# A change to a kernel

A Trainium2 kernel in Tile. Each change is traced through the code before it is run; then its result is given, and at the end why.

## The inputs

From the reference program:

~~~python
D_MODEL = 1024
BATCH = 1
SEQ = 512
DEPTH = 2
GRID_W = 64
CTX_LEN = 256
A_HEADS = 4
A_HD = 64
A_WIDTH = A_HEADS * 2 * A_HD
B_HEADS = 8
B_HD = 64
B_WIDTH = B_HEADS * B_HD
B_DECAY_RANK = 64
B_ICL_RANK = 64
B_GATE_RANK = 128
C_WIDTH = 512
N_BRANCH = 3
IN_SIZES = (A_WIDTH, A_WIDTH, A_WIDTH,
            B_WIDTH, B_WIDTH, B_WIDTH,
            B_DECAY_RANK, B_ICL_RANK, B_GATE_RANK,
            C_WIDTH, C_WIDTH, C_WIDTH,
            N_BRANCH * D_MODEL)
N_IN = 3 * A_WIDTH + 3 * B_WIDTH + B_DECAY_RANK + B_ICL_RANK + B_GATE_RANK + 3 * C_WIDTH + N_BRANCH * D_MODEL
N_EXPERTS = 16
EXPERT_FF = 1024
CAPACITY_FACTOR = 2
ROPE_THETA = 10000.0
Q_BLOCK = 128
NORM_EPS = 1e-6
GN_EPS = 64e-5
kernel_name = "hybrid_diffusion_trunk"
~~~

The reference program's inputs, by name, type and shape:

~~~text
x: float32 [1, 512, 1024]
c: float32 [1, 1024]
ctx: float32 [1, 256, 1024]
c_ctx: float32 [1024]
norm1_g: float32 [2, 1024]
norm2_g: float32 [2, 1024]
ada_w: float32 [2, 1024, 6144]
ada_b: float32 [2, 6144]
w_in: float32 [2, 1024, 7936]
q_norm_g: float32 [2, 64]
k_norm_g: float32 [2, 64]
diff_lambda: float32 [2, 4, 64]
diff_subln_g: float32 [2, 128]
rwkv_conv_w: float32 [2, 3, 1536]
rwkv_w0: float32 [2, 2, 512]
rwkv_w_up: float32 [2, 2, 64, 512]
rwkv_a0: float32 [2, 2, 512]
rwkv_a_up: float32 [2, 2, 64, 512]
rwkv_g_up: float32 [2, 128, 512]
rwkv_k_k: float32 [2, 512]
rwkv_k_a: float32 [2, 512]
rwkv_r_k: float32 [2, 8, 64]
rwkv_ln_g: float32 [2, 512]
rwkv_ln_b: float32 [2, 512]
conv_w: float32 [2, 3, 512]
w_branch: float32 [2, 3, 512, 1024]
w_out: float32 [2, 1024, 1024]
router_w: float32 [2, 1024, 16]
exp_w1: float32 [2, 16, 1024, 1024]
exp_w3: float32 [2, 16, 1024, 1024]
exp_w2: float32 [2, 16, 1024, 1024]
~~~

## The kernel

This version passes the check below. Parts that the changes do not touch are left out, as marked.

~~~python
import math
from contextlib import ExitStack
import concourse.bass as bass
import concourse.tile as tile
from concourse import mybir
from concourse.masks import make_identity
F32 = mybir.dt.float32
F32R = mybir.dt.float32r
F16 = mybir.dt.float16
BF16 = mybir.dt.bfloat16
I32 = mybir.dt.int32
AF = mybir.ActivationFunctionType
# ... lines 13 to 16 left out
P = 128
D = 1024
KT = 8
SEQ = 512
CTX = 256
N = CTX + SEQ
NB = N // P
DEPTH = 2
NE = 16
CL = SEQ // 8
CC = CTX // 8
HD = 64
CH = 64
NCH = N // CH
# ... lines 31 to 35 left out
C_Q, C_K, C_V = 0, 512, 1024
# ... lines 37 to 51 left out
class Trunk:
# ... lines 53 to 61 left out
    def mm(self, out, lhsT, rhs, start, stop):
        return self.leg(self.nc.tensor.matmul(out, lhsT, rhs, start=start, stop=stop))
# ... lines 64 to 94 left out
    def load_w(self, src, row0, nk, col0, ncol, pool=None):
        nc, pool = self.nc, pool or self.wp
        raw = self.wp.tile([P, nk, ncol], F32, name="w_raw", tag="w_raw", bufs=self.w_bufs + 1)
# ... lines 98 to 100 left out
        hi = pool.tile([P, nk, ncol], F32R, name="w_hi", tag="w_hi", bufs=self.w_bufs)
        nc.scalar.activation(hi, raw, AF.Copy)
        lo = pool.tile([P, nk, ncol], F32R, name="w_lo", tag="w_lo", bufs=self.w_bufs)
        self.lo_eng.tensor_tensor(lo, raw, hi.bitcast(F32), ALU.subtract)
        return hi, lo
    def unit(self, col, full, use, end=None, hp=None):
        tc, hp = self.tc, self.fill_hp if hp is None else hp
        with tc.high_priority(hp):
            hi, lo = self.load_w(self.i["w_in"][self.l], 0, KT, col, P)
        yield 0.0
        pairs = ((hi, self.hhi), (hi, self.hlo), (lo, self.hhi))
        for a, n in ((CTX, SEQ), (0, CTX))[:2 if full else 1]:
            ps = self.psmm.tile([P, 512], F32, name="pw", tag=self.fl_tag, bufs=self.mm_bufs[self.fl_tag])
            for k in range(KT):
# ... lines 115 to 117 left out
                if k == KT - 1:
                    with tc.high_priority(hp):
                        use(a, n, ps[:, :n])
                yield 3 * n / 2400
        if end:
            with tc.high_priority(hp):
                end()
    def piece(self, l, g, k, t):
        nc, i, tc = self.nc, self.i, self.tc
        ws = []
        with tc.high_priority(self.fill_hp):
            if k == 0:
                t["row"] = self.ada_rows(l, g, self.rp)
            for h in range(2):
                w = self.wp.tile([P, 2, 512], F32, name="ada_w", tag="w_raw", bufs=self.w_bufs + 1)
                c0 = g * 2048 + h * 1024
                nc.sync.dma_start(w.rearrange("p a n -> p (a n)"), i["ada_w"][l, k * P:(k + 1) * P, c0:c0 + 1024])
                ws.append(w)
        yield 0.0
# ... lines 137 to 144 left out
        yield 0.9
# ... lines 146 to 183 left out
    def consts(self, ctx):
        nc, tc = self.nc, self.tc
        cp = self.cp = ctx.enter_context(tc.tile_pool(reuse_waits="tile", name="const", bufs=1))
# ... lines 187 to 199 left out
    def masks(self, mk):
# ... lines 201 to 208 left out
        same, a, b = (mk.tile([P, P], F32, name=n) for n in ("mk_s", "mk_a", "mk_b"))
# ... lines 210 to 221 left out
        for h in range(2):
            hs = slice(64 * h, 64 * h + 64)
            v.tensor_copy(self.scc[hs], self.scm[hs, :, :, hs])
        for l in range(6):
            blk(a, l + 1)
            blk(b, l)
            v.tensor_tensor(a, a, b, ALU.subtract)
# ... lines 229 to 232 left out
    def layer_params(self, l, pp, ps, tag):
# ... lines 234 to 247 left out
        pt = ps.tile([P, P], F32, name="prm_t", tag=tag)
# ... lines 249 to 255 left out
        a["c1"], a["c0"], a["c02"] = d[:, 16:20], d[:, 20:24], d[:, 24:28]
        v.tensor_copy(a["c1"], cols[:, R_KA:R_KA + 4])
        v.tensor_scalar(a["c0"], cols[:, R_KA:R_KA + 4], -1.0, 1.0, ALU.mult, ALU.add)
# ... lines 259 to 263 left out
        sc = a["msc"] = cp.tile([P, 2, 2, KT], F32, name="scl", tag="scl")
        a["s1"], a["s2"], a["sh1"], a["sh2"] = sc[:, 0], sc[:, 1], mc[:, 0], mc[:, 2]
# ... lines 266 to 288 left out
    def ada_rows(self, l, g, pool):
# ... lines 290 to 292 left out
        for j in range(4):
            c0 = g * 2048 + j * 512
            for w in range(2):
                nc.sync.dma_start(row[32 * j + w:32 * j + w + 1], self.i["ada_b"][l:l + 1, c0:c0 + 512])
        return row
    def ada(self, l, g, pool, ps, tag):
# ... lines 299 to 301 left out
        for k in range(KT):
            for h in range(2):
                w = pool.tile([P, 2, 512], F32, name="ada_w", tag="ada_w", bufs=8)
                c0 = g * 2048 + h * 1024
                nc.sync.dma_start(w.rearrange("p a n -> p (a n)"), i["ada_w"][l, k * P:(k + 1) * P, c0:c0 + 1024])
# ... lines 307 to 311 left out
    def ada_load(self, l, g, pool, tag, bufs=1):
# ... lines 313 to 316 left out
        pt = ps.tile([P, 4, P], F32, name="pac", tag=tag)
# ... lines 318 to 323 left out
    def row_bcast(self, dst, rows, c, w, ps, tag):
        for j in range(2):
# ... lines 326 to 328 left out
            self.nc.scalar.activation(dst[:, j * 512:(j + 1) * 512], pb, AF.Copy)
# ... lines 330 to 341 left out
    def norm_T(self, npool, ps, xs, seg):
# ... lines 343 to 345 left out
        for k in range(KT):
# ... lines 347 to 350 left out
            sc, sh = self.s1[:, s, k:k + 1], self.sh1[:, s, k:k + 1]
# ... lines 352 to 354 left out
            nc.scalar.activation(h, src, AF.Identity, bias=sh, scale=sc)
            if False:
                nc.scalar.activation(hi, h, AF.Copy)
            else:
                v.tensor_copy(hi, h)
            (nc.gpsimd if k % 2 == 1 else v).tensor_tensor(lo, h, hi.bitcast(F32), ALU.subtract)
# ... lines 361 to 366 left out
    def conv_evac(self, dst, j, a, n, ps):
        nc = self.nc
        w = [self.cols[:, R_CONV + 12 * t + j:R_CONV + 12 * t + j + 1] for t in range(3)]
        nc.scalar.activation(dst[:, a:a + n], ps, AF.Copy, scale=w[1])
# ... lines 371 to 386 left out
        bank = lambda n: self.psmm.tile([P, 512], F32, name=n, tag="mm", bufs=self.mm_bufs["mm"])
# ... lines 388 to 391 left out
    def lora(self, full):
        nc, rp = self.nc, self.rp
        self.wal = rp.tile([P, N], F32, name="wal", tag="wal", bufs=1)
        self.sgl = rp.tile([P, N], F32, name="sgl", tag="sgl", bufs=1)
# ... lines 396 to 404 left out
    def pair(self, p, full):
# ... lines 406 to 410 left out
        def load():
            for d in range(2):
                cs = slice(p * P, (p + 1) * P)
                nc.sync.dma_start(self.ups[0:64, d], self.i["rwkv_w_up"][self.l, d, :, cs])
                nc.sync.dma_start(self.ups[64:128, d], self.i["rwkv_a_up"][self.l, d, :, cs])
        def proj(name, col, j, whole):
            def use(a, n, ps):
                if getattr(q, name, None) is None:
                    setattr(q, name, rp.tile([P, N], F32, name="p" + name, tag="p" + name, bufs=2))
                self.conv_evac(getattr(q, name), j, a, n, ps)
            return self.unit(col + p * P, whole, use, hp=self.prep_hp)
# ... lines 422 to 444 left out
        def rows(s):
            self.need(q.u["value"])
            b0, nb = SEGB[s]
            vt = q.vt[s] = rp.tile([P, 2 * nb, HD], F32, name="vt", tag=f"vt{s}")
            self.requarter(q.v[:, b0 * P:], nb, lambda c, h: vt[64 - 64 * h:128 - 64 * h, c::2])
        def rates(s):
# ... lines 451 to 479 left out
            for d in range(2):
                o = slice(None, None, 1 - 2 * d)
                nc.gpsimd.tensor_copy(lm[:, d], D[:, d, o, 32])
                v.tensor_tensor(
                    D[:, d, o], D[:, d, o], lm[:, d, :, None].to_broadcast([P, nch, 65]), ALU.subtract
                )
                nc.gpsimd.tensor_copy(f[:, d], D[:, d, o, 64 - 64 * d])
            x = slice(max(n0 - 1, 0), n0 + nch - 1)
            nc.gpsimd.tensor_tensor(q.f[:, :, x], q.f[:, :, x], q.lm[:, :, x.start + 1:x.stop + 1], ALU.add)
            nc.scalar.activation(q.f[:, :, x], q.f[:, :, x], AF.Exp, scale=S_DEC)
        def bonus(s):
            b0, nb = SEGB[s]
            a, n = b0 * P, nb * P
            if full or s:
# ... lines 494 to 499 left out
                nc.scalar.activation(
                    t, t, AF.Identity, bias=self.c02[:, p:p + 1], scale=self.c1[:, p:p + 1]
# ... lines 502 to 511 left out
    def requarter(self, src, nb, dst):
        nc = self.nc
        pt = self.psmm.tile([P, 4, P], F32, name="rq", tag="mm", bufs=self.mm_bufs["mm"])
        for b in range(nb):
            self.tr(pt[:, b], src[:, b * P:(b + 1) * P])
        for c in range(2):
            for h in range(2):
                s = pt[64 * c:64 * c + 64, :nb, 64 * h:64 * h + 64]
                if h:
                    nc.scalar.activation(dst(c, h), s, AF.Copy)
                else:
                    nc.vector.tensor_copy(dst(c, h), s)
    def window(self, q, n, emit, kb):
# ... lines 525 to 527 left out
        c0, c1 = chunks(n)
        two = lambda t: self.two(t.rearrange("p (c i) -> p c i", i=64), c0, c1)
# ... lines 530 to 543 left out
        nc.scalar.activation(
            t1, th, AF.Identity, bias=self.c0[:, p:p + 1], scale=self.c1[:, p:p + 1]
# ... lines 546 to 554 left out
        yield
# ... lines 556 to 558 left out
        for h in range(2):
            hs, ho = slice(64 * h, 64 * h + 64), slice(64 - 64 * h, 128 - 64 * h)
# ... lines 561 to 568 left out
        yield
        g.sc = rp.tile([P, 2, 2, P], F32, name="sc", tag="sc", bufs=4)
# ... lines 571 to 576 left out
        for h in range(2):
            ho = slice(64 - 64 * h, 128 - 64 * h)
            v.tensor_tensor(g.sv[ho, :, h, :nm], ps[ho, 0, :, :nm], self.scc[ho, :, :nm], ALU.mult)
        hi = lambda t: t.rearrange("p d m (h i) -> p d m h i", h=2)[:, :, :nm]
        if emit:
            hi = lambda t: t.rearrange("p d m (h i) -> p (d m) h i", h=2)
            in0 = ps[:, 1].rearrange("p d m i -> p (d m) i")[:, :, None].to_broadcast([P, 4, 2, 64])
            v.tensor_tensor(hi(g.sc), in0, hi(self.scm), ALU.mult)
        else:
            hi = lambda t: t[:, :, 0].rearrange("p d (h i) -> p d h i", h=2)
            in0 = ps[:, 1, :, 0, None].to_broadcast([P, 2, 2, 64])
            v.tensor_tensor(hi(g.sc), in0, hi(self.scm), ALU.mult)
        if n < NCH - 1:
# ... lines 590 to 595 left out
            nc.scalar.activation(g.tok[0:64], pt[0:64, :, 0::3], AF.Copy)
            nc.scalar.activation(g.tok[64:128], pt[64:128, :, 2:0:-1], AF.Copy)
        yield
# ... lines 599 to 602 left out
        nc.gpsimd.tensor_tensor(
            nb, g.sc[:, :, 0], self.ident[:, None].to_broadcast([P, 2, P]), ALU.add
        )
        x = xt = None
        for l in range(6):
# ... lines 608 to 613 left out
            if l == 0:
# ... lines 615 to 617 left out
                yield
# ... lines 619 to 623 left out
            if l < 5:
# ... lines 625 to 629 left out
                nc.scalar.activation(x, ps2, AF.Copy)
# ... lines 631 to 633 left out
            nc.scalar.activation(xt, ps, AF.Copy)
            if l < 5:
                yield
        g.xt = xt
    def value_rows(self, q, n):
        t = self.rp.tile([P, 2, 2, HD], F32, name="V", tag="V", bufs=3)
        s, z0, z1, _ = seg_chunks(n)
        for h in range(2):
            ho = slice(64 - 64 * h, 128 - 64 * h)
            self.nc.gpsimd.tensor_copy(t[ho, :, h], self.two(q.vt[s][ho], z0, z1))
        return t
    def chain(self, q, n, V, emit):
# ... lines 646 to 648 left out
        halves = [slice(0, 64), slice(64, 128)]
# ... lines 650 to 655 left out
        if n and not last:
            sf = rp.tile([P, 2, HD], F32, name="sf", tag="sf")
            fc = q.f[:, :, n - 1]
            for h, hs in enumerate(halves):
                nc.gpsimd.tensor_tensor(
                    sf[hs], V[hs, :, h], fc[hs, :, None].to_broadcast([64, 2, HD]), ALU.mult
                )
        pz = self.psz.tile([P, 2, 2, HD], F32, name="pz", tag="z")
# ... lines 664 to 669 left out
        py = self.psz.tile([P, 2, 2, HD], F32, name="py", tag="y")
        pss, yy = py[:, 0], py[:, 1]
        sa = None
        for it in range(2):
            r = rp.tile([P, 2, HD], F32R, name="zr", tag="zr", bufs=2)
            if it:
                v.tensor_tensor(r, zz, sa, ALU.subtract)
            else:
                nc.scalar.activation(r, zz, AF.Copy)
# ... lines 679 to 681 left out
            if not it:
                sa = rp.tile([P, 2, HD], F32, name="sa", tag="sa", bufs=2)
                nc.scalar.activation(sa, aa, AF.Copy)
                self.mark()
                for d in range(2):
                    self.mma(zz[:, d], g.sc[:, d, 0], sa[:, d])
# ... lines 688 to 695 left out
        if emit:
            sa = rp.tile([P, 2, HD], F32, name="sa", tag="sa", bufs=2)
            nc.scalar.activation(sa, aa, AF.Copy)
# ... lines 699 to 710 left out
        if emit:
            for d in range(2):
                self.mma(yy[:, d], g.sc[:, d, 1], sa[:, d])
# ... lines 714 to 719 left out
        if emit:
            s, z0, z1, nch = seg_chunks(n)
            if n % 4 == 0 and n < 8:
                q.y[s] = rp.tile([P, 2, nch, HD], F32, name="y", tag=f"y{s}")
            ysl = self.two(q.y[s].rearrange("p d c x -> p (d c) x"), z0, nch + z1)
            nc.scalar.activation(ysl, yy, AF.Copy)
        return out
    def readout(self, q, s):
# ... lines 728 to 733 left out
        bc = lambda t: t[:, :, :, None].to_broadcast([P, 2, nch, HD])
        v.tensor_reduce(m_, y, axis=AX.X, op=ALU.add)
        v.tensor_scalar(m_, m_, 1.0 / HD, None, ALU.mult)
        v.tensor_tensor(y, y, bc(m_), ALU.subtract)
        var = rp.tile([P, 2, nch], F32, name="var", tag=f"var{s}")
        sq = rp.tile([P, 8, HD], F32, name="ysq", tag="t512", bufs=2)
# ... lines 740 to 742 left out
        v.tensor_scalar(var, var, 1.0 / HD, GN_EPS, ALU.mult, ALU.add)
# ... lines 744 to 757 left out
    def rwkv_phase(self, full):
        nc, tc = self.nc, self.tc
        with ExitStack() as st:
            self.rp = st.enter_context(tc.tile_pool(reuse_waits="tile", name="rw", bufs=1))
# ... lines 762 to 796 left out
            def do(*fs, hp=4000):
                r = None
                with tc.high_priority(hp):
# ... lines 800 to 816 left out
            do(call(q.rates, 0), call(q.removal, 0), hp=self.prep_hp)
            ahead(0, (3,))
            do(call(q.rows, 0), hp=self.prep_hp)
            ahead(0, (6, 6, 3))
            do(call(q.rates, 1), call(q.removal, 1), call(q.rows, 1), hp=self.prep_hp)
# ... lines 822 to 824 left out
            for p, q in enumerate(pairs):
# ... lines 826 to 836 left out
                for c in range(NCH):
# ... lines 838 to 840 left out
                    s = do(lambda: self.chain(q, c, s, full or c >= 4), hp=self.hp)
# ... lines 842 to 844 left out
                    do(*when.get(c, ()), hp=self.prep_hp)
                do(call(self.readout, q, 1), hp=self.prep_hp)
# ... lines 847 to 851 left out
    hp = 9000
# ... lines 853 to 855 left out
    def conv_branch(self, p, full):
# ... lines 857 to 860 left out
        t = {}
        def first(a, n, ps):
            if "cg" not in t:
                t["cg"] = rp.tile([P, N], F32, name="cg", tag="st0")
            nc.scalar.activation(t["cg"][:, a:a + n], ps, AF.Copy)
        def second(a, n, ps):
            cg = t["cg"]
            if "y" not in t:
                t["y"] = rp.tile([P, N], F32, name="cy", tag="st1")
            y = t["y"]
            v.tensor_tensor(cg[:, a:a + n], cg[:, a:a + n], ps, ALU.mult)
            nc.scalar.activation(y[:, a:a + n], cg[:, a:a + n], AF.Copy, scale=cw[1])
            v.scalar_tensor_tensor(
                y[:, a + 1:a + n], cg[:, a:a + n - 1], cw[0], y[:, a + 1:a + n], ALU.mult, ALU.add
            )
            v.scalar_tensor_tensor(
                y[:, a:a + n - 1], cg[:, a + 1:a + n], cw[2], y[:, a:a + n - 1], ALU.mult, ALU.add
            )
        def third(a, n, ps):
            v.tensor_tensor(t["y"][:, a:a + n], t["y"][:, a:a + n], ps, ALU.mult)
        def end():
            nc.sync.dma_start(self.ycd[p][:, a0:], t["y"][:, a0:])
        return [
            self.unit(C_CG + p * P, full, first),
            self.unit(C_XV + p * P, full, second),
            self.unit(C_BG + p * P, full, third, end),
        ]
    held = (6, 3)
    def gates(self, j, branches, full):
        nc = self.nc
        a0 = 0 if full else CTX
        def one(b):
            t = {}
            def use(a, n, ps):
                if not t:
                    t["g"] = self.rp.tile([P, N], F32, name="gt", tag=f"st{b % 2}")
                nc.scalar.activation(t["g"][:, a:a + n], ps, AF.Tanh, scale=0.5)
            def end():
                nc.sync.dma_start(self.gd[b][j][:, a0:], t["g"][:, a0:])
            return self.unit(C_GATE + b * D + j * P, full, use, end)
        return [one(b) for b in branches]
    def attn_consts(self, ap):
        nc, i, l = self.nc, self.i, self.l
        v = nc.vector
        rt = ap.tile([P, 2, 4, HD], F32, name="rt")
        nc.sync.dma_start(rt, i["rope"].rearrange("t (b p) d -> p t b d", p=P))
        self.gain, self.rope = {}, {}
        for n in ("q", "k"):
            g = ap.tile([P, HD], F32, name=f"g_{n}")
            nc.sync.dma_start(g, i[f"{n}_norm_g"][l].partition_broadcast(P))
            r = ap.tile([P, 2, 4, HD], F32, name=f"r_{n}")
            v.tensor_tensor(r[:, 0], rt[:, 0], g[:, None].to_broadcast([P, 4, HD]), ALU.mult)
            for h in range(2):
                hs, ho = slice(32 * h, 32 * h + 32), slice(32 - 32 * h, 64 - 32 * h)
                v.tensor_tensor(
                    r[:, 1, :, hs], rt[:, 1, :, hs], g[:, None, ho].to_broadcast([P, 4, 32]), ALU.mult
                )
            self.gain[n], self.rope[n] = g, r
        lv = ap.tile([P, 4, HD], F32, name="lv")
        nc.sync.dma_start(lv.rearrange("p a b -> p (a b)"), i["diff_lambda"][l].rearrange("a b -> (a b)").partition_broadcast(P))
        pr = ap.tile([P, 2, HD], F32, name="lpr")
        v.tensor_tensor(pr, lv[:, 0:4:2], lv[:, 1:4:2], ALU.mult)
        e = ap.tile([P, 2], F32, name="le")
        v.tensor_reduce(e, pr, axis=AX.X, op=ALU.add)
        nc.scalar.activation(e, e, AF.Exp)
        self.nlam = ap.tile([P, 1], F32, name="nlam")
        v.tensor_tensor(self.nlam, e[:, 1:2], e[:, 0:1], ALU.subtract)
        v.tensor_scalar(self.nlam, self.nlam, -self.lam_init, None, ALU.add)
    def w_in_tm(self, col, blocks, evac):
        ws = [self.load_w(self.i["w_in"][self.l], 4 * P * j, 4, col, 256) for j in range(2)]
        for b in blocks:
            pt = self.psmm.tile([P, 512], F32, name="pt", tag="mm")[:, :256]
            ts = slice(b * P, (b + 1) * P)
            for k in range(KT):
                hi, lo = ws[k // 4]
                for n, (h, w) in enumerate(((self.hhi, hi), (self.hhi, lo), (self.hlo, hi))):
                    self.mm(pt, h[:, k, ts], w[:, k % 4], k == 0 and n == 0, k == KT - 1 and n == 2)
            evac(b, pt)
            yield
    def qk_rows(self, n, hp, blocks):
# ... lines 941 to 947 stand in the diff
            sq = ap.tile([P, 4, HD], F32, name="asq", tag="asq", bufs=2)
            nc.scalar.activation(sq, pv, AF.Square)
            nc.scalar.activation(x[:, b], pv, AF.Copy)
            v.tensor_reduce(ss[:, b], sq, axis=AX.X, op=ALU.add)
        yield from self.w_in_tm((C_Q if n == "q" else C_K) + 256 * hp, blocks, evac)
        s_ = ss[:, b0:]
        v.tensor_scalar(s_, s_, 1.0 / HD, NORM_EPS, ALU.mult, ALU.add)
        rn = self.rsqrt(ap, s_, [P, nb, 4], "ar")
        xb = x[:, b0:]
        v.tensor_tensor(xb, xb, rn[:, :, :, None].to_broadcast([P, nb, 4, HD]), ALU.mult)
        if b0 == 0:
            g = self.gain[n][:, None, None].to_broadcast([P, 2, 4, HD])
            v.tensor_tensor(x[:, 0:2], x[:, 0:2], g, ALU.mult)
        for b in range(2, NB):
            c, s = (self.rope[n][:, t, b - 2] for t in range(2))
            t = ap.tile([P, 4, HD], F32, name="rot", tag="rot", bufs=2)
            for h in range(2):
                hs, ho = slice(32 * h, 32 * h + 32), slice(32 - 32 * h, 64 - 32 * h)
                nc.gpsimd.tensor_tensor(
                    t[:, :, hs], x[:, b, :, ho], s[:, None, hs].to_broadcast([P, 4, 32]), ALU.mult
                )
            v.tensor_tensor(x[:, b], x[:, b], c[:, None].to_broadcast([P, 4, HD]), ALU.mult)
            v.tensor_tensor(x[:, b], x[:, b], t, ALU.add)
        return x
    def attention(self, full):
        nc, tc = self.nc, self.tc
        with ExitStack() as st:
            ap = self.ap = self.rp = st.enter_context(tc.tile_pool(reuse_waits="tile", name="at", bufs=1))
            self.mm_bufs, self.fl_tag = {"mm": 2}, "mm"
            self.psmm = st.enter_context(tc.tile_pool(reuse_waits="tile", name="apm", bufs=2, space=PSUM))
# ... lines 978 to 983 stand in the diff
                xk = yield from self.qk_rows("k", hp, list(range(NB)))
                xq = yield from self.qk_rows("q", hp, qb)
                xv = ap.tile([P, NB, 256], F32, name="xv", tag="xv", bufs=2)
                for h2 in range(2):
                    heads[2 * hp + h2] = {"xk": xk, "xq": xq, "xv": xv, "h2": h2, "qb": qb}
                yield from self.w_in_tm(
                    C_V + 256 * hp, range(NB), lambda b, pt: nc.scalar.activation(xv[:, b], pt, AF.Copy))
            order = qb[2:] + qb[:2] if full else qb
            for _ in rows(0):
                pass
            fill = rows(1)
            for _ in self.head_start(heads[0]):
                next(fill, None)
            seq = [(h, n, b) for h in range(4) for n, b in enumerate(order)]
            late = [u for b, j in self.late for u in self.gates(j, (b,), full)]
            late = (c for u in late for c in u)
            due, per = 0.0, self.late_per[self.l]
            def more(t):
                nonlocal due
                due += t
                while due > 0:
                    c = next(late, None)
                    if c is None:
                        break
                    due -= c
            for j in range(len(seq) + 1):
                if j < len(seq):
                    h, n, b = seq[j]
                    self.head_scores(heads[h], b)
                if j:
                    h, n, b = seq[j - 1]
                    next(fill, None)
                    if h >= self.late_from:
                        more(per if b > 1 else per / 2)
                    self.head_block(heads[h], b)
                    if n == self.at_end and h:
                        self.head_end(heads[h - 1], h - 1)
                    if n == self.at_start[h]:
                        if h == 1:
                            for _ in fill:
                                pass
                        for _ in self.head_start(heads[h + 1]):
                            if next(fill, self) is self:
                                more(per / 4)
            more(1e9)
            self.head_end(heads[3], 3)
    at_start, at_end = (0, 1, 1, 9), 0
    late_from, late_per = 1, (3.0, 3.0)
    def head_start(self, t):
        nc, ap, v = self.nc, self.ap, self.nc.vector
        qb, h2 = t["qb"], t["h2"]
        t["o"] = ap.tile([P, NB, P], F32, name="o", tag="o", bufs=2)
# ... lines 1036 to 1042 stand in the diff
                if name == "xq" and b0 < qb[0]:
                    continue
                pt = self.psmm.tile([P, 4, P], F32, name="qkt", tag="mm")
                for b in range(nb):
                    self.tr(pt[:, b], t[name][:, b0 + b, 2 * h2:2 * h2 + 2])
                pv = pt[:, :nb].rearrange("p b t -> p (b t)")
                for m in range(2):
                    r, ro = slice(64 * m, 64 * m + 64), slice(64 - 64 * m, 128 - 64 * m)
                    if name == "xk":
                        nc.scalar.activation(k2[m][r, ts], pv[r], AF.Copy)
                        v.tensor_tensor(k2[m][ro, ts], pv[r], k2[m][r, ts].bitcast(F32), ALU.subtract)
                    else:
# ... lines 1055 to 1073 stand in the diff
            sm = ap.tile([P, 1], F32, name="sm", tag="sm", bufs=4) if m else t["sum"][:, b:b + 1]
            nc.scalar.activation(pr[:, :nk], sc[:, :nk], AF.Exp, bias=mx, accum_out=sm)
            maps.append((pr, sm))
        t[b] = maps
    def head_block(self, t, b):
        nc, ap, v = self.nc, self.ap, self.nc.vector
        xv, o = t["xv"], t["o"]
        nk = CTX if b < 2 else N
        (p0, s0), (p1, s1) = t[b]
        c = ap.tile([P, 1], F32, name="c", tag="c", bufs=2)
        v.reciprocal(c, s1)
        v.scalar_tensor_tensor(c, c, s0, self.nlam, ALU.mult, ALU.mult)
        v.scalar_tensor_tensor(p0[:, :nk], p1[:, :nk], c, p0[:, :nk], ALU.mult, ALU.add)
        wT = ap.tile([P, NB, P], F32, name="wT", tag="wT", bufs=2)
        for b0, nb in ((0, 2),) if nk == CTX else ((0, 4), (4, 2)):
            pt = self.pst.tile([P, 4, P], F32, name="wt", tag="t")
            for bb in range(nb):
                self.tr(pt[:, bb], p0[:, (b0 + bb) * P:(b0 + bb + 1) * P])
            nc.scalar.copy(wT[:, b0:b0 + nb], pt[:, :nb])
        po = self.pst.tile([P, P], F32, name="po", tag="t")
        vs = slice(128 * t["h2"], 128 * t["h2"] + 128)
        for kb in range(nk // P):
            self.mm(po, wT[:, kb], xv[:, kb, vs], kb == 0, kb == nk // P - 1)
        osq = ap.tile([P, P], F32, name="osq", tag="osq")
        nc.scalar.activation(osq, po, AF.Square, accum_out=t["oss"][:, b:b + 1])
        v.tensor_copy(o[:, b], po)
    def head_end(self, t, h):
        nc, ap, v = self.nc, self.ap, self.nc.vector
        o, qb = t["o"], t["qb"]
        s_, r0 = t["oss"][:, qb[0]:], t["sum"][:, qb[0]:]
        v.reciprocal(r0, r0)
        v.tensor_tensor(s_, s_, r0, ALU.mult)
        v.scalar_tensor_tensor(s_, s_, 1.0 / P, r0, ALU.mult, ALU.mult)
        v.tensor_scalar(s_, s_, NORM_EPS, None, ALU.add)
        rn = self.rsqrt(ap, s_, [P, len(qb)], "or")
        v.tensor_tensor(rn, rn, r0, ALU.mult)
        ya = ap.tile([P, N], F32, name="ya", tag="ya")
        for b in qb:
            self.at_on.tensor_scalar(o[:, b], o[:, b], rn[:, b - qb[0]:b - qb[0] + 1], None, ALU.mult)
        for b0, nb in ((0, 2), (2, 4)):
            if b0 < qb[0]:
                continue
            pt = self.psmm.tile([P, 4, P], F32, name="ot", tag="mm")
            for bb in range(nb):
                self.tr(pt[:, bb], o[:, b0 + bb])
            nc.scalar.activation(
                ya[:, b0 * P:(b0 + nb) * P], pt[:, :nb].rearrange("p b t -> p (b t)"), AF.Copy, scale=self.subg
            )
        a0 = qb[0] * P
        nc.scalar.dma_start(self.yad[h][:, a0:], ya[:, a0:])
    def merge(self, gp, full):
        nc, tc, l = self.nc, self.tc, self.l
        v = nc.vector
        a0 = 0 if full else CTX
        segs = ((0, CTX, SEQ), (1, 0, CTX)) if full else ((0, CTX, SEQ),)
        with ExitStack() as st:
            mp = st.enter_context(tc.tile_pool(reuse_waits="tile", name="mg", bufs=1))
            self.psrt = self.rst.enter_context(
                tc.tile_pool(reuse_waits="tile", name="rtps", bufs=2, space=PSUM, side="right"))
            self.psmm = st.enter_context(tc.tile_pool(reuse_waits="tile", name="mgp", bufs=5, space=PSUM))
            self.mm_bufs = {"mm": 5}
            nt = N - a0
            tk = lambda t, a, n: t[..., a - a0:a - a0 + n]
            mt = lambda dt, n: mp.tile([P, nt], dt, name=n, tag="m", bufs=17)
            m = [mt(F32, "m") for _ in range(KT)]
            mhi, mlo = [None] * KT, [None] * KT
            branches = ((1, self.ybd), (2, self.ycd), (0, self.yad))
            order = [b for b in (2, 3, 4, 5, 0, 1) if b * P >= a0]
            with tc.tile_pool(reuse_waits="tile", name="br", bufs=2, side="right") as bp:
                for b, src in branches:
                    hl = bp.tile([P, 2, 4, nt], F32R, name="yhl", tag="hl")
                    hi, lo = hl[:, 0], hl[:, 1]
                    for p in range(4):
                        y = bp.tile([P, nt], F32, name="y", tag="y")
                        nc.sync.dma_start(y, src[p][:, a0:])
                        nc.scalar.activation(hi[:, p], y, AF.Copy)
                        v.tensor_tensor(lo[:, p], y, hi[:, p].bitcast(F32), ALU.subtract)
                    for jp in range(4):
                        wh, wl = self.load_w(self.i["w_branch"][l, b], 0, 4, jp * 256, 256)
                        for j2 in range(2):
                            j = 2 * jp + j2
                            js = slice(j2 * P, j2 * P + P)
# ... lines 1156 to 1169 left out
                            if b == 0:
                                hi_, lo_ = mhi[j], mlo[j] = mt(F32R, "mhi"), mt(F32R, "mlo")
                                nc.scalar.activation(hi_, m[j], AF.Copy)
                                v.tensor_tensor(lo_, m[j], hi_.bitcast(F32), ALU.subtract)
# ... lines 1174 to 1189 left out
            for half, blocks in ((0, lat), (1, lat), (1, ctx), (0, ctx))[:4 if full else 2]:
# ... lines 1191 to 1197 left out
                for b in blocks:
                    x = self.xs[b]
                    ts = slice(b * P - a0, b * P - a0 + P)
                    for c in ws:
                        cs = slice(c * 256, (c + 1) * 256)
                        po = self.psmm.tile([P, 256], F32, name="po", tag="mm", bufs=self.mm_bufs["mm"])
                        for k in range(KT):
                            wh, wl = ws[c][k // 4]
                            for n_, (mm_, w) in enumerate(((mhi, wh), (mhi, wl), (mlo, wh))):
                                self.mm(po, mm_[k][:, ts], w[:, k % 4], k == 0 and n_ == 0, k == KT - 1 and n_ == 2)
# ... lines 1208 to 1222 left out
    def routing(self, full):
# ... lines 1224 to 1229 left out
        pt = self.psmm.tile([P, 2, NE], F32, name="psh", tag="mm", bufs=self.mm_bufs["mm"])
# ... lines 1231 to 1237 left out
        self.lg = self.psrt.tile([P, NB, NE], F32, name="lg", tag="lg", bufs=1)
        self.lgn = self.xp.tile([P, NB, NE], F32, name="lgn", tag="lgn")
    def route(self, b, pool):
# ... lines 1241 to 1245 left out
        for j in range(2):
            pt = self.psrt.tile([P, 4, P], F32, name="pht", tag="rt")
            h = pool.tile([P, 4, P], F32, name="h2", tag="h2", bufs=2)
# ... lines 1249 to 1263 left out
    def router(self, s, mp):
# ... lines 1265 to 1271 left out
        v.tensor_tensor(a, lg, bc(mx), ALU.subtract)
# ... lines 1273 to 1276 left out
        pt = self.psrt.tile([NE, 4, P], F32, name="pat", tag="rt")
        for b in range(n):
            nc.tensor.transpose(pt[:, b], a[:, b], self.ident)
        at = mp.tile([NE, n * P], F32, name="at")
# ... lines 1281 to 1292 left out
        pt = self.psrt.tile([P, 4, NE], F32, name="ppt", tag="rt")
# ... lines 1294 to 1296 left out
    def experts(self, full):
# ... lines 1298 to 1300 left out
        blocks = list(range(B0, NB))
        streams = ((0, 2, 4), (1, 0, 2)) if full else ((0, 2, 4),)
        with ExitStack() as st:
# ... lines 1304 to 1313 left out
            ep = st.enter_context(tc.tile_pool(reuse_waits="tile", name="ex", bufs=1))
# ... lines 1315 to 1320 left out
            for b in self.xs:
                xhi[b] = ep.tile([P, D], F32R, name=f"xhi{b}")
                nc.scalar.activation(xhi[b], self.xn[b], AF.Copy)
                xlo[b] = self.xq.tile([P, D], F32R, name=f"xlo{b}", tag="xn", bufs=len(self.xs) + 1)
                (nc.gpsimd if b in (2, 3) else v).tensor_tensor(xlo[b], self.xn[b], xhi[b].bitcast(F32), ALU.subtract)
# ... lines 1326 to 1359 left out
    def gather(self, grp, full, streams, post, aff, xhi, xlo):
# ... lines 1361 to 1363 left out
        es = slice(4 * grp, 4 * grp + 4)
# ... lines 1365 to 1381 left out
        for s, b0, nb in streams:
            for k in range(KT):
                ks = slice(k * P, (k + 1) * P)
                one, cap, c0 = ((gl, CL, 0), (gc, CC, CL))[s]
# ... lines 1386 to 1389 left out
                nc.scalar.activation(
                    g.xin[:, k, :, c0:c0 + cap], pt, AF.Identity,
                    bias=self.sh2[:, s, k:k + 1], scale=self.s2[:, s, k:k + 1],
                )
        for pr in range(2):
# ... lines 1395 to 1397 left out
            nc.scalar.activation(g.gt[:, pr], pt.rearrange("p b t -> p (b t)"), AF.Copy)
        if full:
# ... lines 1400 to 1402 left out
            nc.scalar.activation(g.gct, pt.rearrange("p b t -> p (b t)"), AF.Copy)
        g.gcol = ep.tile([P, 3], F32, name="gcol", tag="gcol", bufs=2)
        pt = psg.tile([P, 3, NE], F32, name="pga", tag="g")
# ... lines 1406 to 1410 left out
        for e in range(4):
            ge = 4 * grp + e
            hs = slice(64 * (e % 2), 64 * (e % 2) + 64)
            v.tensor_copy(g.gcol[hs, e // 2:e // 2 + 1], pt[hs, e // 2, ge:ge + 1])
            if full:
                qs = slice(32 * e, 32 * e + 32)
# ... lines 1417 to 1429 left out
    def hidden(self, ge, full, g):
# ... lines 1431 to 1436 left out
        for c in range(4):
            w1, w3 = self.load_e("exp_w1", ge, c), self.load_e("exp_w3", ge, c)
            for kk in range(2):
                k = 2 * c + kk
                for nh in range(2):
                    ns = slice(nh * 512, nh * 512 + 512)
                    self.mm(ph[0:64, ns], xl[:, k], w1[:, kk, ns], k == 0, k == 7)
                    self.mm(ph[64:128, ns], xl[:, k], w3[:, kk, ns], k == 0, k == 7)
            if full:
                for kk in range(2):
                    k = 2 * c + kk
                    for j in range(4):
                        w = (w1, w3)[j // 2]
                        ns = slice((j % 2) * 512, (j % 2) * 512 + 512)
                        self.mm(pc[32 * j:32 * j + 32], xc[:, k], w[:, kk, ns], k == 0, k == 7)
        hid = ep.tile([96, 1024], F32, name="hid", tag="hid")
        for nh in range(2):
            ns = slice(nh * 512, nh * 512 + 512)
# ... lines 1455 to 1457 left out
        if full:
            sc = ep.tile([64, 512], F32, name="sc", tag="s", bufs=2)
            nc.scalar.activation(sc, pc[0:64], AF.Silu)
            for j in range(2):
                v.tensor_tensor(
                    hid[64:96, j * 512:(j + 1) * 512], sc[32 * j:32 * j + 32], pc[64 + 32 * j:96 + 32 * j], ALU.mult
                )
        return hid
    def output(self, ge, full, hid, g, g2r):
# ... lines 1467 to 1477 left out
        py = self.psy.tile([P, 512], F32, name="py", tag="py")
# ... lines 1479 to 1493 left out
        for nh in range(2):
            ns = slice(nh * 512, nh * 512 + 512)
# ... lines 1496 to 1499 left out
        if full:
# ... lines 1501 to 1504 left out
            for nh in range(2):
                ns = slice(nh * 512, nh * 512 + 512)
# ... lines 1507 to 1512 left out
    def scatter(self, y, gcol, g2r, gt, b0, nb, by_block=False):
# ... lines 1514 to 1516 left out
        for nh in range(2):
# ... lines 1518 to 1520 left out
            nc.scalar.activation(hi, yn, AF.Copy)
            (v if by_block else self.ylo_eng[nh]).tensor_tensor(lo, yn, hi.bitcast(F32), ALU.subtract)
# ... lines 1523 to 1532 left out
    def run(self):
        nc, tc = self.nc, self.tc
        with ExitStack() as st:
            self.consts(st)
            dp = st.enter_context(tc.tile_pool(name="dram", bufs=1, space=DRAM))
            self.xd = dp.tile([N, D], F32, name="xd")
            self.yad, self.ybd, self.ycd = (
                [dp.tile([P, N], F32, name=f"{n}{p}") for p in range(4)] for n in ("yad", "ybd", "ycd")
            )
            self.ard = [[dp.tile([P, 512], F32, name=f"ard{l}_{g}") for g in range(3)] for l in range(DEPTH)]
            self.gd = [[dp.tile([P, N], F32, name=f"gd{b}_{j}") for j in range(KT)] for b in range(3)]
# ... lines 1544 to 1566 left out
    def layer(self, l, full):
# ... lines 1568 to 1570 left out
        with ExitStack() as st:
            self.wp = pool(st, "w", 2)
            hp = pool(st, "hT")
            self.hhi, self.hlo = (hp.tile([P, KT, N], F32R, name=n) for n in ("hhi", "hlo"))
            with ExitStack() as st2:
# ... lines 1576 to 1578 left out
                if l == 0:
                    with tc.high_priority(self.start_hp):
                        self.cond_cols()
                        self.xs = {b: npool.tile([P, D], F32, name=f"x{b}") for b in range(NB)}
                        for b in range(NB):
# ... lines 1584 to 1600 left out
            if l:
                for b in range(NB):
# ... lines 1603 to 1622 left out
def rope_tables():
    import numpy as np
    half = HD // 2
# ... lines 1626 to 1632 left out
def kernel(**inputs):
    import numpy as np
    import concourse.bacc as bacc
    from concourse.bass_utils import run_bass_kernel_spmd
# ... lines 1637 to 1647 left out
~~~

## The check

Each version is built for the chip and then run in the instruction-level simulator with its race detector on. The run must end, and the outputs must be finite and agree with the reference within bounds. A version can fail by a data race, a semaphore race, a deadlock, NaN or inf, wrong values, a read of memory that it has not written, or a refusal by the build. The simulator fills memory that was never written with NaN and refuses most reads of bytes that still belong to an earlier tile. Tile gives a tile its slot at its first write; tiles of one tag take their slots in the order in which the code first writes them, while other ready work may be reordered; a deadlock over slots is found when the kernel is built.

## Change 1, to the kernel above

~~~diff
--- before.py
+++ after.py
@@ -941,7 +941,7 @@
         nc, ap = self.nc, self.ap
         v = nc.vector
         nb, b0 = len(blocks), blocks[0]
-        x = ap.tile([P, NB, 4, HD], F32, name=f"x{n}", tag=f"x{n}", bufs=2)
+        x = ap.tile([P, NB, 4, HD], F32, name=f"x{n}", tag=f"x{n}", bufs=2 if n == "k" else 1)
         ss = ap.tile([P, NB, 4], F32, name="ass", tag="ass", bufs=2)
         def evac(b, pt):
             pv = pt.rearrange("p (m d) -> p m d", d=HD)
@@ -978,6 +978,10 @@
             self.pss = st.enter_context(tc.tile_pool(reuse_waits="tile", name="aps", bufs=2, space=PSUM))
             self.pst = st.enter_context(tc.tile_pool(reuse_waits="tile", name="apt", bufs=2, space=PSUM))
             self.attn_consts(ap)
+            self.qlo = [[ap.tile([P, N], F32R, name=f"ql{a}{m}") for m in range(2)] for a in range(2)]
+            for a in range(2):
+                for m in range(2):
+                    nc.gpsimd.memset(self.qlo[a][m][64 - 64 * m:128 - 64 * m].bitcast(F32), 0.0)
             qb = list(range(NB)) if full else list(range(2, NB))
             heads = {}
             def rows(hp):
@@ -1036,7 +1040,7 @@
         t["oss"], t["sum"] = (ap.tile([P, NB], F32, name=n, tag=n, bufs=2) for n in ("oss", "sum"))
         k2 = t["k"] = [ap.tile([P, N], F32R, name="ks", tag=f"ks{m}", bufs=2) for m in range(2)]
         q2 = t["q"] = [ap.tile([P, N], F32R, name="qs", tag=f"qs{m}", bufs=2) for m in range(2)]
-        ql = t["ql"] = ap.tile([P, N], F32R, name="ql", tag="ql", bufs=2)
+        ql = t["ql"] = self.qlo[h2]
         for b0, nb in ((0, 2), (2, 4)):
             ts = slice(b0 * P, (b0 + nb) * P)
             for name in ("xk", "xq"):
@@ -1055,19 +1059,19 @@
                         q = q2[m][r, ts]
                         nc.scalar.activation(q, pv[r], AF.Copy, scale=HD ** -0.5)
                         nc.gpsimd.tensor_copy(q2[m][ro, ts], q.bitcast(F32))
-                        v.scalar_tensor_tensor(ql[r, ts], pv[r], HD ** -0.5, q.bitcast(F32), ALU.mult, ALU.subtract)
+                        v.scalar_tensor_tensor(ql[m][r, ts], pv[r], HD ** -0.5, q.bitcast(F32), ALU.mult, ALU.subtract)
                 yield
     def head_scores(self, t, b):
         nc, ap, v = self.nc, self.ap, self.nc.vector
         nk = CTX if b < 2 else N
         maps = []
         for m in range(2):
-            r, bs = slice(64 * m, 64 * m + 64), slice(b * P, b * P + P)
+            bs = slice(b * P, b * P + P)
             sc = self.pss.tile([P, 1024], F32, name="sc", tag="s")
             for c0 in range(0, nk, 512):
                 c1 = min(c0 + 512, nk)
                 self.mm(sc[:, c0:c1], t["q"][m][:, bs], t["k"][m][:, c0:c1], True, False)
-                self.mm(sc[:, c0:c1], t["ql"][r, bs], t["k"][m][r, c0:c1], False, True)
+                self.mm(sc[:, c0:c1], t["ql"][m][:, bs], t["k"][m][:, c0:c1], False, True)
             mx = ap.tile([P, 1], F32, name="mx", tag="mx", bufs=4)
             v.tensor_reduce(mx, sc[:, :nk], axis=AX.X, op=ALU.max, negate=True)
             pr = ap.tile([P, N], F32, name="pr", tag=f"pr{m}", bufs=2)
~~~

### Trace

1. The diff, in its order.
 - `qk_rows`: tag `xq` drops from two slots to one; `xk` keeps two.
 - `attention`: four persistent tiles `self.qlo[a][m]`, each [128, 768] F32R, named `ql00` to `ql11`. One half of the partitions of each is zeroed on GpSimd through an F32 view.
 - `head_start`: `t["ql"]` becomes `self.qlo[h2]`, a list of two tiles, in place of a fresh tile of tag `ql` with two slots.
 - `head_start`: the low part of q is written to `ql[m][r, ts]`.
 - `head_scores`: the second matmul contracts 128 partitions instead of 64, and `r` is dropped.

2. Space. An `x` tile is 6·4·64·4 = 6144 bytes per partition, so one slot fewer frees 6144. Tag `ql` held 2·3072 = 6144 bytes; the four new tiles hold 4·3072 = 12288. The net change is 0 bytes, so capacity does not move.

3. Does the wider matmul read anything unwritten or add a wrong term? For m = 0, `r` is 0:64 and the memset covers `64 - 64 * m:128 - 64 * m`, which is 64:128. For m = 1, `r` is 64:128 and the memset covers 0:64. Each tile therefore has one zero half over all 768 columns and one half written by `scalar_tensor_tensor`. On the other side, `k2[m][r]` holds the rounded k and `k2[m][ro]` its remainder, both written. The extra products are 0 times a finite remainder. When `full` is false, columns 0:256 of the `r` half stay unwritten, but only blocks 2 to 5 are scored, and `bs` for those starts at column 256. The values agree.

4. Are the new operands legal? The memset targets SBUF on GpSimd, with starts 0 or 64. The matmul operands start at partition 0 with 128 rows, and both are F32R. The `scalar_tensor_tensor` takes one PSUM tensor, `pv[r]`, and one SBUF tensor, `q`, on the same partitions. The Trainium skill allows VectorE at most one PSUM tensor input, which this keeps. Whether the builder checks who produced an F32R operand is not printed.

5. Is `qlo[0]` overwritten by head 2 while head 0 still needs it? `at_start = (0, 1, 1, 9)`, so `head_start(heads[2])` is traced after `seq[j - 1]` = (1, 1). By then `head_scores` has been traced for every block of head 0 and for blocks 0 to 2 of head 1's order. `head_start(heads[3])` follows (2, 1), after all scores of head 1. The writes come later in program order than the reads, and Tile tracks write-after-read on the tile. The zero halves are never rewritten. This closes.

6. Now the `xq` slot. Who reads pair 0's `xq` last? `heads[0]` and `heads[1]` both carry it, and `head_start` reads it in `self.tr(pt[:, b], t[name][:, b0 + b, 2 * h2:2 * h2 + 2])`. The last reader is thus `head_start(heads[1])`, its `xq` step at `b0` = 2. The slot cannot be given to pair 1 before that transpose. Does `fill = rows(1)` write pair 1's `xq` earlier in the code?

7. Counting the fills with `full` true.
 - `head_start(heads[0])` yields four times: xk/0, xq/0, xk/2, xq/2. Each yield takes one `next(fill, None)`. `rows(1)` begins with `qk_rows("k", ...)` over six blocks, one yield each, so fills 1 to 4 do k blocks 0 to 3.
 - At j = 0 there is no fill.
 - At j = 1, `next(fill, None)` is fill 5, k block 4. Then (h, n) = (0, 0) meets `n == self.at_start[h]`, and `head_start(heads[1])` starts.
 - After xk/0: fill 6, k block 5.
 - After xq/0: fill 7 finishes the k rows, enters `qk_rows("q", ...)`, and traces q block 0 with its `evac`.
 - After xk/2: fill 8, q block 1 with its `evac`.
 - Only then comes the xq/2 transpose of head 1, the last read of pair 0's `xq`.
 So two evacuations into the new tile are traced ahead of the release they need.

8. Could the scheduler simply run the xq/2 transpose ahead of them? It is other work and might be reordered, so its own resources decide. It needs `pt = self.psmm.tile([P, 4, P], F32, name="qkt", tag="mm")`. The pool is `bufs=2`, and `w_in_tm` takes `name="pt", tag="mm"` from the same two slots. Call them A and B.
 - Fill 7: the matmuls of q block 0 write `pt` in one slot, say A. `evac` can run its Square into `asq`, but `nc.scalar.activation(x[:, b], pv, AF.Copy)` needs the single `xq` slot and stays blocked. A is not released, because that Copy is one of its readers.
 - xk/2: `qkt` takes B, is evacuated into `k2`, and B comes free.
 - Fill 8: q block 1's `pt` is the next first write of the tag, so it takes B. Its Copy writes the same blocked tile, so B is held too.
 - xq/2: `qkt` needs a `mm` slot, and both are held.
 First writes within a tag follow code order, so xq/2's `qkt` cannot overtake the `pt` of fills 7 and 8.

9. The circle: both `mm` slots wait for Copies into pair 1's `xq`; that tile waits for the release of pair 0's `xq`; that release waits for the xq/2 transpose; the transpose waits for a `mm` slot. With two `xq` slots the Copies had a place of their own and A and B drained.

10. With `full` false: xq/0 is skipped by `b0 < qb[0]`, so each `head_start` yields three times. Fills 1 to 3 and 4 do k blocks 0 to 3; head 1's xk/0 takes k block 4, xk/2 takes k block 5, then xq/2 is traced, and fill 7 starts pair 1's `xq`. That layer has no circle. The lines that choose `full` per layer are left out, but the code carries a full context path through every phase, with DEPTH = 2, so one full layer is to be expected.

11. Weighing: the zero-padded `qlo` arithmetic and its reuse across heads hold. The single `xq` slot forms a slot cycle in a full layer on every schedule that keeps tag order, and it would be met while the kernel is being built, before any value exists. The forecast is a deadlock.

Verdict before the run: it deadlocks (chance of passing: 4 in 100).

### Result

The version deadlocked.

~~~text
DeadlockException: Deadlock detected!
Tile w_hi_12732 (needed by I-12733, InstActivation from kernel.py::102) is waiting for a slot of tag 'w_hi' (without tag= or offset=, a tile's tag is its name) of pool 'w' (bufs=3); all of that tag's slots are held by w_hi_12340, w_hi_12346, w_hi_12726.
Tile xq_12336 (needed by I-12377, InstActivation from kernel.py::950) is waiting for a slot of tag 'xq' (without tag= or offset=, a tile's tag is its name) of pool 'at' (bufs=1); all of that tag's slots are held by xq_11590.
Tile w_raw_13535 (needed by I-13536, InstDMACopy from kernel.py::98) is waiting for a slot of tag 'w_raw' (without tag= or offset=, a tile's tag is its name) of pool 'w' (bufs=4); all of that tag's slots are held by w_raw_12730, w_raw_12882, w_raw_13157, w_raw_13327.
Tile qkt_12417 (needed by I-12418, InstMatmult from kernel.py::82) is waiting for a slot of tag 'mm' of pool 'apm' (bufs=2); all of that tag's slots are held by pt_12350, pt_12388.
If the tiles on a line above must be live at the same time, raise bufs= for their tag or give some of them another tag.
  line 1648, in kernel: with tile.TileContext(nc, schedule_with_timeline_sim=True) as tc:
~~~

## Trying a fix

Steps 7 to 9 found it: the Copy I-12377 at line 950 needs `xq_12336`, the sole slot is held by `xq_11590`, and `qkt_12417` finds `mm` full of `pt_12350` and `pt_12388`. The repair must trace head 1's last transpose before pair 1's q rows; a second `xq` slot would cost 6144 bytes.

~~~diff
--- before.py
+++ after.py
@@ -1028,5 +1028,5 @@
                                 pass
                         for _ in self.head_start(heads[h + 1]):
-                            if next(fill, self) is self:
+                            if h and next(fill, self) is self:
                                 more(per / 4)
             more(1e9)
~~~

With `full` true, head 1's start now follows fill 5, so all of its `xq` transposes precede fill 7. The drain at h = 1 still completes pair 1 before head 2. Tile sizes and slots stay put. New is V loading beside a late unit: two fill weights plus one make three, within `w_hi`'s three slots. The zeroing of F32R tiles through F32 views, not yet proven by a run, remains the main risk. Chance of passing: 84 in 100.

The patched version passed the check.

The pass confirms that the ring is gone with one `xq` slot and the full-height `qlo` matmul kept; the patched version was not run on a chip. The patch cures the fault. "The repair must trace head 1's last transpose before pair 1's q rows" is too strict: by the slot count of step 8, with q block 0 alone ahead, one `mm` slot stays free. It gives up all fills during `head_start(heads[1])`, k block 5 included, also with `full` false. A second `xq` slot in `qk_rows` would also break the ring, but neither alternative was run, and the printed lines do not show that the 6144 bytes fit.

## Why change 1 failed

The deciding rule comes from the stated check: first writes of one tag keep the order of the code. A transpose that holds the last read of a tile therefore cannot pass earlier tiles of its own PSUM tag, even when the release of those tiles waits for that read. Before the change, the second `xq` slot protected these lines: the Copies had a free destination, so the `mm` slots drained whatever the fill order.

On a chip. The build stops while the instructions are being ordered, so no program exists and nothing reaches a chip.

The trace in hindsight. Steps 7 and 8 decided it, and they hold: the recount places two q evacuations ahead of the final `xq` transpose.

Step 10's "one full layer is to be expected" rested on left-out lines. The message fits it, since by the same count a layer with `full` false traces the final transpose before fill 7.

Step 4 left open whether the builder objects to the F32R operands. The patched version keeps the `qlo` memset, the `ql[m][r, ts]` write and the full-height matmul, so its pass settles that for the build and simulator, and agrees with the arithmetic of step 3. It also keeps `at_start` as it was, so the reuse across heads in step 5 passed at the printed points.

To carry over. When a tag loses a slot, see whether a later tile's first write is now traced before the last read of the tile whose slot it needs; where generators interleave the code, count the yields. Then check whether that last read needs a slot, of any tag, that is held by a tile which the blocked write must release.
